# A change to a kernel

A Trainium2 kernel in Tile. Each change is traced through the code before it is run; then its result is given, and at the end why.

## The inputs

From the reference program:

~~~python
D_MODEL = 1024
BATCH = 1
SEQ = 512
DEPTH = 1
N_HEADS = 4
HEAD_DIM = D_MODEL // 8
MIX_W = N_HEADS * HEAD_DIM
N_BRANCH = 3
CHUNK = 64
GLA_RANK = 16
GLA_TAU = 16
CONV_K = 4
D_FF = 4 * D_MODEL
EPS = 1e-6
kernel_name = 'hybrid_mlstm_gla_gdn_block'
_first_inputs = setup_inputs
_narrow_inputs = setup_inputs
~~~

The reference program's inputs, by name, type and shape:

~~~text
x: float32 [1, 512, 1024]
w_in: float32 [1, 1024, 9248]
b_if: float32 [1, 8]
w_gla_lr: float32 [1, 16, 512]
b_gla: float32 [1, 512]
conv_gdn: float32 [1, 4, 1536]
a_log: float32 [1, 4]
dt_bias: float32 [1, 4]
g_norm_mix: float32 [1, 1024]
g_norm_mlp: float32 [1, 1024]
g_head_mlstm: float32 [1, 512]
g_head_gla: float32 [1, 512]
g_head_gdn: float32 [1, 512]
w_up: float32 [1, 3, 512, 1024]
w_out: float32 [1, 1024, 1024]
w_mlp_in: float32 [1, 1024, 4096]
w_mlp_out: float32 [1, 4096, 1024]
g_final: float32 [1024]
~~~

## The kernel

This version passes the check below. Parts that the changes do not touch are left out, as marked.

~~~python
from contextlib import ExitStack
import concourse.bass as bass
import concourse.tile as tile
from concourse import mybir
from concourse._compat import with_exitstack
F32 = mybir.dt.float32
F32R = mybir.dt.float32r
I32 = mybir.dt.int32
U8 = mybir.dt.uint8
AF = mybir.ActivationFunctionType
ALU = mybir.AluOpType
P = 128
D = 1024
S = 512
H = 4
NC = 4
MW = 512
DFF = 4096
EPS = 1e-6
NEG = -1.0e30
NSLOT = 47
SLOTN = 516
NTMP = 5
C_ID, C_M0, C_M1, C_SGN, C_LV, C_N = 0, 128, 256, 384, 385, 545
P_GMIX, P_GMLP, P_GM, P_GL, P_GD, P_BGLA, P_CONV, P_BIAS, P_ALOG, P_N = 0, 8, 16, 20, 24, 28, 32, 80, 81, 82
T_DK, T_DV, T_DQ, T_MQ, T_MK, T_LQ, T_LK, T_GATE = 0, 2, 4, 6, 8, 10, 12, 14
G_DZ, G_MV, G_MO, G_LV, G_LR = 0, 1, 2, 3, 4
class Stream:
    def __init__(self):
        self.t = 0.0
        self.done = {}
        self.sides = []
    def cost(self, us):
        self.t += us
    def mark(self, key, lat=2.0):
        self.done[key] = self.t + lat
    def add(self, gen):
        self.sides.append([gen, 0.0, None])
    def poll(self):
        again = True
        while again:
            again = False
            for sd in list(self.sides):
                gen, ready, need = sd
                if need is not None:
                    if not all(k in self.done for k in need):
                        continue
                    ready = sd[1] = max(ready, max(self.done[k] for k in need))
                    sd[2] = None
                if ready > self.t:
                    continue
                try:
                    y = next(gen)
                except StopIteration:
                    self.sides.remove(sd)
                    continue
                if isinstance(y, tuple):
                    sd[2] = y
                else:
                    sd[1] = self.t + y
                again = True
                break
    def drain(self, key):
        while key not in self.done:
            self.t += 0.5
            self.poll()
            assert self.sides or key in self.done, key
        self.t = max(self.t, self.done[key])
@with_exitstack
def hybrid_block(ctx, tc, x, w_cm, w_tm, w_sc, w_up, w_out, w_mi, w_mo, w_lr, prm, cst, g_fin, out, dbg=None):
    nc = tc.nc
    cp = ctx.enter_context(tc.tile_pool(name="cp", bufs=1))
    wp = ctx.enter_context(tc.tile_pool(name="wp", bufs=3))
    sp = ctx.enter_context(tc.tile_pool(name="sp", bufs=NSLOT))
    ep = ctx.enter_context(tc.tile_pool(name="ep", bufs=1))
    tp = ctx.enter_context(tc.tile_pool(name="tp", bufs=2))
    gp = ctx.enter_context(tc.tile_pool(name="gp", bufs=4, space=bass.MemoryType.PSUM))
    mp = ctx.enter_context(tc.tile_pool(name="mp", bufs=4, space=bass.MemoryType.PSUM))
    st = Stream()
    ctx.enter_context(tc.manual_schedule(engines={mybir.EngineType.PE}))
    def slot(name, dt=F32, n=S):
        return sp.tile([P, SLOTN], dt, name=name, tag="s")[:, :n]
    def tmp(name, dt=F32):
        return ep.tile([P, S], dt, name=name, tag="e", bufs=NTMP)
    def gps(name):
        return gp.tile([P, 512], F32, name=name, tag="g")
    def mps(name):
        return mp.tile([P, 512], F32, name=name, tag="m")
    def small(name, n, dt=F32, bufs=4):
        return tp.tile([P, n], dt, name=name, tag=f"t{n}", bufs=bufs)
    def h4(t):
        return t.rearrange("p (a b) -> p a b", a=4)
    def bc(col, n=P):
        return col.unsqueeze(2).broadcast_to([col.shape[0], col.shape[1], n])
    def blk(i, w=P):
        return slice(i * w, (i + 1) * w)
    def mm(o, a, b, start=True, stop=True):
        nc.tensor.matmul(o, a, b, start=start, stop=stop)
        st.cost(max(0.056, o.shape[-1] / 600.0))
    def tr(o, a, idn=None):
        nc.tensor.transpose(o, a, ident if idn is None else idn)
        st.cost(max(0.056, o.shape[-1] / 1200.0))
    def mm3(ps, ah, al, bh, bl, first, last):
        nc.tensor.matmul(ps, al, bh, start=first, stop=False)
        nc.tensor.matmul(ps, ah, bl, start=False, stop=False)
        nc.tensor.matmul(ps, ah, bh, start=False, stop=last)
        st.cost(3 * max(0.109, ps.shape[-1] / 2360.0))
    def rsqrt(o, v, n):
        i = small("rs_i", n, I32)
        t = small("rs_t", n)
        y = i.bitcast(F32)
        nc.vector.tensor_single_scalar(i, v.bitcast(I32), 1, op=ALU.logical_shift_right)
        nc.vector.tensor_scalar(i, i, -1.0, float(0x5F3759DF), op0=ALU.mult, op1=ALU.add)
        for k in range(3):
            nc.vector.tensor_mul(t, y, y)
            nc.vector.scalar_tensor_tensor(t, t, -0.5, v, op0=ALU.mult, op1=ALU.mult)
            nc.vector.scalar_tensor_tensor(o if k == 2 else y, t, 1.5, y, op0=ALU.add, op1=ALU.mult)
    cs = cp.tile([P, C_N], F32, name="cs")
    pr = cp.tile([P, P_N], F32, name="pr")
    nc.scalar.dma_start(cs[:, :C_LV], cst[:, :C_LV])
    nc.scalar.dma_start(pr, prm)
    ident = cs[:, C_ID:C_ID + P]
    ones = cp.tile([P, 1], F32, name="ones")
    nc.gpsimd.memset(ones, 1.0)
    xh = cp.tile([P, 8, S], F32R, name="uh", tag="uh")
    xl = cp.tile([P, 8, S], F32R, name="ul", tag="ul")
    def norm_tile(src, r, gcol, dh, dl, t, nm):
        for hf in range(2):
            un = tmp(f"{nm}n{t}{hf}")
            if hf == 0:
                nc.scalar.mul(un, src[hf], r)
            else:
                nc.vector.tensor_scalar_mul(un, src[hf], r)
            ps = mps(f"{nm}p{t}{hf}")
            for j in range(4):
                tr(ps[:, blk(j)], un[:, blk(j)])
            for j in range(4):
                k = hf * 4 + j
                g = pr[:, gcol + k:gcol + k + 1]
                nc.scalar.mul(dh[:, k, blk(t)], ps[:, blk(j)], g)
                nc.vector.scalar_tensor_tensor(dl[:, k, blk(t)], ps[:, blk(j)], g, dh[:, k, blk(t)].bitcast(F32),
                                               op0=ALU.mult, op1=ALU.subtract)
    def row_rstd(halves, nm):
        ss = small(nm + "ss", 2)
        for hf in range(2):
            sq = tmp(nm + "sq")
            nc.scalar.activation(sq, halves[hf], AF.Square, accum_out=ss[:, hf:hf + 1])
        v = small(nm + "v", 1)
        nc.vector.tensor_add(v, ss[:, 0:1], ss[:, 1:2])
        nc.vector.tensor_scalar(v, v, 1.0 / D, EPS, op0=ALU.mult, op1=ALU.add)
        r = small(nm + "r", 1)
        rsqrt(r, v, 1)
        return r
    rsc = tp.tile([P, 8, 32], F32, name="rsc", bufs=1)
    for t in range(4):
        xs = [slot(f"x{t}{hf}") for hf in range(2)]
        for hf in range(2):
            nc.sync.dma_start(xs[hf], x[blk(t), hf * 512:(hf + 1) * 512])
        if t == 0:
            nc.sync.dma_start(rsc, w_sc)
        r = row_rstd(xs, f"x{t}")
        norm_tile(xs, r, P_GMIX, xh, xl, t, "u")
    def load_w(src, name):
        a, b = src.shape[1], src.shape[2]
        r = wp.tile([P, a, b], F32, name=name + "r", tag="raw")
        nc.sync.dma_start(r, src)
        h_ = wp.tile([P, a, b], F32R, name=name + "h", tag="wh")
        l_ = wp.tile([P, a, b], F32R, name=name + "l", tag="wl")
        nc.scalar.copy(h_, r)
        nc.vector.tensor_sub(l_, r, h_.bitcast(F32))
        return h_, l_
    def load_w1(src, name):
        r = wp.tile([P, 512], F32, name=name + "r", tag="raw")
        nc.sync.dma_start(r, src)
        h_, l_ = slot(name + "h", F32R), slot(name + "l", F32R)
        nc.scalar.copy(h_, r)
        nc.vector.tensor_sub(l_, r, h_.bitcast(F32))
        return h_, l_
    def proj_cm(idx, name, evac):
        for j in range(2):
            wh, wl = load_w(w_cm[2 * idx + j], f"{name}{j}")
            ps = gps(f"{name}p{j}")
            for k in range(8):
                mm3(ps, wh[:, k], wl[:, k], xh[:, k], xl[:, k], k == 0, k == 7)
                st.poll()
            evac(j, ps)
        st.mark(name)
    def proj_tm(g, name, evac):
        pss = [gps(f"{name}p{t}") for t in range(4)]
        for half in range(2):
            for q in range(2):
                wh, wl = load_w(w_tm[g, 2 * half + q], f"{name}{half}{q}")
                for t in range(4):
                    for kk in range(2):
                        k = half * 4 + q * 2 + kk
                        mm3(pss[t], xh[:, k, blk(t)], xl[:, k, blk(t)], wh[:, kk], wl[:, kk], k == 0, k == 7)
                    if half and q:
                        evac(t, pss[t])
                    st.poll()
        st.mark(name)
    def silu_to(dst, ps, name):
        sg = tmp(name)
        nc.scalar.activation(sg, ps, AF.Sigmoid)
        nc.vector.tensor_mul(dst, sg, ps)
    def softplus_(yt, nm):
        e = tmp(nm + "e")
        nc.scalar.activation(e, yt, AF.Abs)
        nc.scalar.activation(e, e, AF.Exp, scale=-1.0)
        ln = tmp(nm + "ln")
        nc.scalar.activation(ln, e, AF.Ln, bias=1.0)
        w = tmp(nm + "w")
        nc.vector.tensor_scalar(w, e, 1.0, -1.0, op0=ALU.add, op1=ALU.add)
        nc.gpsimd.tensor_sub(e, e, w)
        nc.gpsimd.tensor_add(ln, ln, e)
        nc.vector.scalar_tensor_tensor(yt, yt, 0.0, ln, op0=ALU.max, op1=ALU.add)
    def branch_out(tok, gcol, nm, res):
        for h in range(4):
            ps = mps(f"{nm}o{h}")
            for c in range(4):
                tr(ps[:, blk(c)], tok[c][:, blk(h)])
            g = pr[:, gcol + h:gcol + h + 1]
            hh = slot(f"{nm}hh{h}", F32R)
            hl = slot(f"{nm}hl{h}", F32R)
            nc.scalar.mul(hh, ps, g)
            nc.vector.scalar_tensor_tensor(hl, ps, g, hh.bitcast(F32), op0=ALU.mult, op1=ALU.subtract)
            res.append((hh, hl))
            yield 0.5
        st.mark(nm, 1.5)
    wsh = wp.tile([P, 8, P], F32R, name="wsh", tag="wh")
    wsl = wp.tile([P, 8, P], F32R, name="wsl", tag="wl")
    nc.gpsimd.memset(wsh.bitcast(F32), 0.0)
    nc.gpsimd.memset(wsl.bitcast(F32), 0.0)
    for d0, s0, n in ((0, 0, 20), (32, 20, 4), (64, 24, 4), (96, 28, 4)):
        nc.scalar.copy(wsh[:, :, d0:d0 + n], rsc[:, :, s0:s0 + n])
        nc.vector.tensor_sub(wsl[:, :, d0:d0 + n], rsc[:, :, s0:s0 + n], wsh[:, :, d0:d0 + n].bitcast(F32))
    psc = gps("psc")
    for t in range(4):
        for k in range(8):
            mm3(psc[:, blk(t)], wsh[:, k], wsl[:, k], xh[:, k, blk(t)], xl[:, k, blk(t)], k == 0, k == 7)
    nc.scalar.dma_start(cs[:, C_LV:], cst[:, C_LV:])
    st.mark("sc")
    rows = slot("rows")
    col = cp.tile([P, 4, 4, 4], F32, name="col")
    b_c, B_c, a_c, lb_c = (col[:, :, g].rearrange("p c h -> p h c") for g in range(4))
    cw = cp.tile([P, 7, 16], F32, name="cw")
    def hc(i):
        return cw[:, i].rearrange("p (h c) -> p h c", h=4)
    NB, BETA, NBE, ENM, EKT, RK, RQ = range(7)
    bl = cp.tile([P, 16], F32, name="bl")
    ebl = cp.tile([P, 16], F32, name="ebl")
    eb = cp.tile([P, 16], F32, name="eb")
    scr = nc.dram_tensor("scr_rows", (12, S), F32, kind="Internal").ap()
    em = [[None, None] for _ in range(4)]
    def gen_scalars():
        yield ("sc",)
        nc.scalar.copy(rows, psc)
        y = tmp("scy")
        nc.vector.tensor_scalar(y, rows, pr[:, P_BIAS:P_BIAS + 1], cs[:, C_SGN:C_SGN + 1], op0=ALU.add, op1=ALU.mult)
        li = tmp("li")
        nc.vector.tensor_copy(li[64:68], y[64:68])
        softplus_(y, "sc")
        scl = small("scl", 1)
        nc.scalar.activation(scl, pr[:, P_ALOG:P_ALOG + 1], AF.Exp)
        nc.vector.tensor_scalar(y, y, scl, -1.0, op0=ALU.mult, op1=ALU.mult)
        csum = tmp("csum")
        nc.gpsimd.memset(csum, 0.0)
# ... lines 267 to 318 left out
        def f(j, ps):
            h = h0 + j
            w = lambda i: pr[:, P_CONV + (which * 4 + h) * 4 + i:P_CONV + (which * 4 + h) * 4 + i + 1]
            a = slot(f"cv{which}{h}")
            nc.scalar.mul(a, ps, w(3))
            for d in (1, 2, 3):
                nc.vector.scalar_tensor_tensor(a[:, d:], ps[:, :S - d], w(3 - d), a[:, d:], op0=ALU.mult, op1=ALU.add)
            sg = tmp("cvs")
            nc.scalar.activation(sg, a, AF.Sigmoid)
            nc.gpsimd.tensor_mul(a, a, sg)
            dst[h] = a
            st.mark(f"cv{which}{h}", 6.0)
# ... lines 331 to 341 left out
        v4 = small("v4", 4)
# ... lines 343 to 356 left out
    def gen_v(h):
        yield (f"cv2{h}", "cols")
        pv = mps(f"pv{h}")
        for c in range(4):
            tr(pv[:, blk(c)], vc[h][:, blk(c)])
        t = slot(f"bv{h}")
        nc.vector.tensor_mul(h4(t), h4(pv), bc(cw[:, BETA, blk(h, 4)]))
        bvh[h] = t
    ub = slot("ub")
    ub4 = ub.rearrange("p (c h t) -> p c h t", c=4, h=4)
    def gen_q(h):
        yield (f"cv0{h}", f"kn{h}")
        sq = tmp("sqq")
# ... lines 370 to 373 left out
        for u in range(2):
# ... lines 375 to 382 left out
            for i in range(4):
                sl = blk(i, 32)
                (nc.vector if u else nc.gpsimd).tensor_scalar_mul(ub4[sl, 2 * u:2 * u + 2, h, :], em[h][u][sl, :, 1, sl], -1.0)
        psq = mps(f"psq{h}")
        for c in range(4):
            mm(psq[:, c:c + 1], sq[:, blk(c)], ones)
        v4 = small("v4", 4)
        nc.vector.tensor_scalar_add(v4, psq[:, :4], EPS)
        rsqrt(cw[:, RQ, blk(h, 4)], v4, 4)
        nc.vector.tensor_scalar_mul(cw[:, RQ, blk(h, 4)], cw[:, RQ, blk(h, 4)], float(P) ** -0.5)
        st.mark(f"pg{h}", 2.0)
    dz = [None] * 4
    hdT = []
    def gen_gdn():
        yield tuple(f"pg{h}" for h in range(4))
        scu = nc.dram_tensor("scr_u", (4, 32, 16, 32), F32, kind="Internal").ap()
        scx = nc.dram_tensor("scr_x", (4, 16, 32, 32), F32, kind="Internal").ap()
        Z = tp.tile([64, 32, 32], F32, name="Z", bufs=1)
        nc.sync.dma_start(scu.rearrange("i s c t -> (i s) (c t)"), ub)
        for i in range(4):
            nc.sync.dma_start(Z[blk(i, 16)], scu[i].rearrange("s c t -> c s t"))
        Zf = Z.rearrange("p a b -> p (a b)")
        tm = tp.tile([64, 256], F32, name="tmU", bufs=1)
        for s in range(30, 0, -1):
            n = 31 - s
            t_ = tm[:, :s * n].rearrange("p (a b) -> p a b", a=s)
            nc.vector.tensor_mul(t_, Z[:, 0:s, s:s + 1].broadcast_to([64, s, n]), Z[:, s:s + 1, s + 1:].broadcast_to([64, s, n]))
            nc.vector.tensor_add(Z[:, 0:s, s + 1:], Z[:, 0:s, s + 1:], t_)
        nc.vector.memset(Zf[:, ::33], 1.0)
        nc.sync.dma_start(scx.rearrange("i c s t -> (i c) (s t)"), Zf)
        xb = slot("xb")
        for i in range(4):
            nc.sync.dma_start(xb[blk(i, 32)].rearrange("p (c t) -> p c t", c=16), scx[i].rearrange("c s t -> s c t"))
        xb4 = xb.rearrange("p (c h t) -> p c h t", c=4, h=4)
        xn = slot("xn")
        nc.vector.transpose(xn, xb)
        xn4 = xn.rearrange("p (c h t) -> p c h t", c=4, h=4)
        for h in range(4):
            for i in range(4):
                for u in range(2):
                    (nc.vector if u else nc.gpsimd).tensor_copy(em[h][u][blk(i, 32), :, 1, blk(i, 32)], xb4[blk(i, 32), 2 * u:2 * u + 2, h, :])
        yield 42.0
        pY = mps("pY")
        for c in range(4):
            for h in range(4):
                o = blk(c * 4 + h, 32)
                for i in (0, 2):
                    mm(pY[blk(i + 1, 32), o], em[h][c // 2][blk(i, 32), c % 2, 1, blk(i + 1, 32)], xn4[blk(i, 32), c, h, :])
        Yt = slot("Yt")
        for i in (1, 3):
            nc.vector.tensor_scalar_mul(Yt[blk(i, 32)], pY[blk(i, 32)], -1.0)
        yield 2.5
        pZ = mps("pZ")
        pT = mps("pT")
        for c in range(4):
            for h in range(4):
# ... lines 439 to 456 left out
        for half in range(2):
# ... lines 458 to 463 left out
        for half in range(2):
# ... lines 465 to 475 left out
        for c in range(4):
# ... lines 477 to 526 left out
            for h in range(4):
                nc.vector.scalar_tensor_tensor(dz[c][:, blk(h)], o_[:, blk(h)], f4[:, h:h + 1], dz[c][:, blk(h)], op0=ALU.mult, op1=ALU.mult)
            hd.append(dz[c])
            if dbg is not None:
                nc.sync.dma_start(dbg["hd"][blk(c)], hd[c])
            yield 0.6
        yield 6.0
        yield from branch_out(hd, P_GD, "hd", hdT)
    for h in range(4):
        st.add(gen_k(h))
        st.add(gen_v(h))
        st.add(gen_q(h))
    st.add(gen_gdn())
    for i in range(2):
        proj_cm(T_DK + i, f"dk{i}", conv_evac(1, kc, 2 * i))
        proj_cm(T_DQ + i, f"dq{i}", conv_evac(0, qc, 2 * i))
        proj_cm(T_DV + i, f"dv{i}", conv_evac(2, vc, 2 * i))
    mq, mk = [None] * 4, [None] * 4
    def keep(dst, h0, nm, scale=None):
        def f(j, ps):
            t = slot(f"{nm}{h0 + j}")
            if scale is None:
                nc.scalar.copy(t, ps)
            else:
                nc.scalar.mul(t, ps, scale)
            dst[h0 + j] = t
        return f
    mv, smo = [None] * 4, [None] * 4
    def mv_evac(t, ps):
        v = slot(f"mv{t}", n=516).rearrange("p (h d) -> p h d", h=4)
        nc.vector.memset(v[:, :, P:P + 1], 1.0)
        nc.scalar.copy(v[:, :, :P], h4(ps))
        mv[t] = v
    hmT = []
    def gen_mlstm(h):
        yield ("mv", "mo", f"mk{h // 2}", "cols") + ((f"mqk{h - 1}",) if h else ())
        nm = ep.tile([P, S], F32, name=f"nm{h}", tag="nm", bufs=3)
        nc.gpsimd.dma_start(nm, scr[8 + h].partition_broadcast(P))
        md = ep.tile([P, S], F32, name=f"md{h}", tag="nm", bufs=3)
        nc.gpsimd.tensor_add(h4(md), h4(nm), cs[:, C_M0:C_M0 + P].rearrange("p (o b) -> p o b", o=1).broadcast_to([P, 4, P]))
        yield 4.0
        pt = []
        for j in range(4):
            e = ep.tile([P, S], F32, name=f"me{h}{j}", tag="me", bufs=5)
            bias = a_c[:, h, j:j + 1]
            nc.scalar.activation(e[:, blk(j)], md[:, blk(j)], AF.Exp, bias=bias)
            if j < 3:
                nc.scalar.activation(e[:, (j + 1) * P:], nm[:, (j + 1) * P:], AF.Exp, bias=bias)
            pq = mps(f"mqk{h}{j}")
            mm(pq[:, j * P:], mk[h][:, blk(j)], mq[h][:, j * P:])
            nc.vector.tensor_mul(e[:, j * P:], e[:, j * P:], pq[:, j * P:])
            pt.append(e)
            yield 1.0
        st.mark(f"mqk{h}", 0.0)
        yield 1.0
        for t2 in range(2):
            pn = mps(f"mn{h}{t2}")
            n2 = pn[:, :2 * (P + 1)].rearrange("p (t d) -> p t d", t=2)
            for tt in range(2):
                t = 2 * t2 + tt
                for j in range(t + 1):
                    mm(n2[:, tt], pt[j][:, blk(t)], mv[j][:, h, :], start=(j == 0), stop=(j == t))
            den = n2[:, :, P]
            d2 = small("d2", 2)
            nc.vector.tensor_scalar_mul(d2, den, -1.0)
            nc.vector.tensor_max(d2, d2, den)
            nc.vector.tensor_max(d2, d2, cw[:, ENM, h * 4 + 2 * t2:h * 4 + 2 * t2 + 2])
            r2 = small("r2", 2)
            nc.vector.reciprocal(r2, d2)
            for tt in range(2):
                t = 2 * t2 + tt
                nc.vector.scalar_tensor_tensor(smo[t][:, blk(h)], n2[:, tt, :P], r2[:, tt:tt + 1], smo[t][:, blk(h)], op0=ALU.mult, op1=ALU.mult)
            yield 0.5
        st.mark(f"mn{h}", 1.0)
    def gen_mfin():
        yield tuple(f"mn{h}" for h in range(4))
        hm = smo
        for t in range(4):
            ss = small("sso", 4)
            for h in range(4):
                sq = small("sqk", P)
                nc.scalar.activation(sq, hm[t][:, blk(h)], AF.Square, accum_out=ss[:, h:h + 1])
            v4 = small("v4", 4)
            nc.vector.tensor_scalar(v4, ss, 1.0 / P, EPS, op0=ALU.mult, op1=ALU.add)
            f4 = small("f4", 4)
            rsqrt(f4, v4, 4)
            nc.gpsimd.tensor_mul(h4(hm[t]), h4(hm[t]), bc(f4))
            if dbg is not None:
                nc.sync.dma_start(dbg["hm"][blk(t)], hm[t])
        yield 10.0
        yield from branch_out(hm, P_GM, "hm", hmT)
    for h in range(4):
        st.add(gen_mlstm(h))
    st.add(gen_mfin())
    def smo_evac(t, ps):
        smo[t] = slot(f"smo{t}")
        nc.scalar.activation(smo[t], ps, AF.Sigmoid)
    def dz_evac(t, ps):
        dz[t] = slot(f"dz{t}")
        silu_to(dz[t], ps, "dzs")
    proj_tm(G_MV, "mv", mv_evac)
    proj_tm(G_MO, "mo", smo_evac)
    proj_tm(G_DZ, "dz", dz_evac)
    for i in range(2):
        proj_cm(T_MQ + i, f"mq{i}", keep(mq, 2 * i, "mqs", float(P) ** -0.5))
        proj_cm(T_MK + i, f"mk{i}", keep(mk, 2 * i, "mks"))
    lq, lk, lv, lr = [None] * 4, [None] * 4, [None] * 4, [None] * 4
    lsum = cp.tile([P, 16], F32, name="lsum")
    elt = cp.tile([P, 16], F32, name="elt")
    lAT, lqe, lkt = [None] * 4, [None] * 4, [None] * 4
    hlT = []
    lrw = slot("lrw")
    def lmask(i):
        m = cs[:, C_LV + i * 32:C_LV + (i + 1) * 32].bitcast(U8)
        return m.rearrange("p (o b) -> p o b", o=1).broadcast_to([P, 4, P])
    def gen_gla(h):
        yield ("lv", f"lk{h // 2}") + ((f"la{h - 1}",) if h else ())
        if h == 0:
            nc.gpsimd.memset(lrw, 0.0)
            nc.sync.dma_start(lrw[4:20, :], w_lr)
            yield 3.0
        pz = mps(f"pz{h}")
        mm(pz, lrw[:, blk(h)], rows)
        yb = tmp(f"lb{h}")
        nc.vector.tensor_scalar(yb, pz, pr[:, P_BGLA + h:P_BGLA + h + 1], -1.0, op0=ALU.add, op1=ALU.mult)
        softplus_(yb, "lg")
        nc.vector.tensor_scalar_mul(yb, yb, -1.0 / 16.0)
        b = ep.tile([P, S], F32, name=f"lbs{h}", tag="nm", bufs=3)
# ... lines 655 to 680 left out
        for li_, L in enumerate((64, 32, 16, 8, 4, 2, 1)):
# ... lines 682 to 684 left out
            w = ep.tile([P, S], F32, name=f"lw{h}", tag="me", bufs=5)
# ... lines 686 to 744 left out
    yt, yh, yl = [None] * 8, [None] * 8, [None] * 8
    def merge(bi, n, hT, key):
        for dp in range(4):
            sgs = [None, None]
            def gate_evac(j, ps):
                sgs[j] = slot(f"sg{n}{dp}{j}")
                nc.scalar.activation(sgs[j], ps, AF.Sigmoid)
            proj_cm(T_GATE + n * 4 + dp, f"gt{n}{dp}", gate_evac)
            if dp == 0:
                st.drain(key)
            uh, ul = load_w(w_up[n, dp], f"ups{n}{dp}")
            for j in range(2):
                d = dp * 2 + j
                ps = gps(f"upp{n}{d}")
                for k in range(4):
                    mm3(ps, uh[:, k, blk(j)], ul[:, k, blk(j)], hT[k][0], hT[k][1], k == 0, k == 3)
                    st.poll()
                sg = sgs[j]
                nc.vector.tensor_mul(sg, sg, ps)
                if bi == 0:
                    yt[d] = sg
                elif bi == 1:
                    nc.gpsimd.tensor_add(yt[d], yt[d], sg)
                else:
                    nc.vector.tensor_add(yt[d], yt[d], sg)
                    yh[d] = slot(f"yh{d}", F32R)
                    yl[d] = slot(f"yl{d}", F32R)
                    nc.scalar.copy(yh[d], yt[d])
                    nc.vector.tensor_sub(yl[d], yt[d], yh[d].bitcast(F32))
    merge(0, 0, hmT, "hm")
    def lv_evac(t, ps):
        lv[t] = slot(f"lv{t}")
        nc.scalar.copy(lv[t], ps)
    def lr_evac(t, ps):
        lr[t] = slot(f"lr{t}")
        silu_to(lr[t], ps, "lrs")
    for h in range(4):
        st.add(gen_gla(h))
    st.add(gen_lfin())
    proj_tm(G_LV, "lv", lv_evac)
    for i in range(2):
        proj_cm(T_LQ + i, f"lq{i}", keep(lq, 2 * i, "lqs", float(P) ** -0.5))
        proj_cm(T_LK + i, f"lk{i}", keep(lk, 2 * i, "lks"))
    merge(1, 2, hdT, "hd")
    proj_tm(G_LR, "lr", lr_evac)
    merge(2, 1, hlT, "hl")
    x2 = [[None, None] for _ in range(4)]
    for hf in range(2):
        for t in range(4):
            x2[t][hf] = slot(f"x2{t}{hf}")
            nc.sync.dma_start(x2[t][hf], x[blk(t), blk(hf, 512)])
        ws = []
        for k in range(8):
            ws.append(load_w1(w_out[hf, k], f"wo{hf}{k}"))
        for t in range(4):
            ps = gps(f"wo{hf}{t}")
            for k in range(8):
                mm3(ps, yh[k][:, blk(t)], yl[k][:, blk(t)], ws[k][0], ws[k][1], k == 0, k == 7)
                st.poll()
            nc.vector.tensor_add(x2[t][hf], x2[t][hf], ps)
            if hf:
                st.mark(f"x2{t}", 0.8)
    uh2 = cp.tile([P, 8, S], F32R, name="uh2", tag="uh")
    ul2 = cp.tile([P, 8, S], F32R, name="ul2", tag="ul")
    for t in range(4):
        r = row_rstd(x2[t], f"y{t}")
        norm_tile(x2[t], r, P_GMLP, uh2, ul2, t, "v")
    NG = 8
    for g in range(NG):
        hs_ = []
        for i in range(2):
            for j in range(2):
                wh, wl = load_w(w_mi[g * 4 + i * 2 + j], f"mi{g}{i}{j}")
                ps = gps(f"mip{g}{i}{j}")
                for k in range(8):
                    mm3(ps, wh[:, k], wl[:, k], uh2[:, k], ul2[:, k], k == 0, k == 7)
                rl = tmp("rl")
                nc.scalar.activation(rl, ps, AF.Relu)
                a_h = slot("ah", F32R)
                a_l = slot("al", F32R)
                nc.scalar.activation(a_h, rl, AF.Square)
                nc.vector.tensor_mul(rl, rl, rl)
                nc.vector.tensor_sub(a_l, rl, a_h.bitcast(F32))
                hs_.append((a_h, a_l))
        last = g == NG - 1
        wts = []
        for hf in range(2):
            w_ = []
            for i in range(2):
                if last:
                    w_ += [load_w1(w_mo[g, hf, i, :, kk], f"mo{g}{hf}{i}{kk}") for kk in range(2)]
                else:
                    wh, wl = load_w(w_mo[g, hf, i], f"mo{g}{hf}{i}")
                    w_ += [(wh[:, kk], wl[:, kk]) for kk in range(2)]
            wts.append(w_)
        for t, hf in ([(t, hf) for t in range(4) for hf in range(2)] if last else [(t, hf) for hf in range(2) for t in range(4)]):
            ps = gps(f"mop{g}{t}{hf}")
            for k in range(4):
                mm3(ps, hs_[k][0][:, blk(t)], hs_[k][1][:, blk(t)], wts[hf][k][0], wts[hf][k][1], k == 0, k == 3)
            nc.vector.tensor_add(x2[t][hf], x2[t][hf], ps)
    gf = [slot(f"gf{hf}") for hf in range(2)]
    for hf in range(2):
        nc.sync.dma_start(gf[hf], g_fin[blk(hf, 512)].partition_broadcast(P))
    for t in range(4):
        r = row_rstd(x2[t], f"z{t}")
        for hf in range(2):
            nc.vector.scalar_tensor_tensor(x2[t][hf], x2[t][hf], r, gf[hf], op0=ALU.mult, op1=ALU.mult)
            nc.sync.dma_start(out[blk(t), blk(hf, 512)], x2[t][hf])
_INS = ['x', 'w_cm', 'w_tm', 'w_sc', 'w_up', 'w_out', 'w_mi', 'w_mo', 'w_lr', 'prm', 'cst', 'g_fin']
def _consts():
    import numpy as np
    c = np.zeros((P, C_N), np.float32)
    i = np.arange(P)
    c[:, C_ID:C_ID + P] = np.eye(P)
    s, t = i[:, None], i[None, :]
    c[:, C_M0:C_M0 + P] = np.where(t >= s, 0.0, NEG)
    c[:, C_M1:C_M1 + P] = np.where(t > s, 0.0, NEG)
    lv = np.zeros((P, 5, P), np.uint8)
    for n, L in enumerate((8, 4, 2, 1)):
        same = (s // (2 * L)) == (t // (2 * L))
        lv[:, n] = same & (s % (2 * L) < L) & (t % (2 * L) >= L)
    c[:, C_LV:C_LV + 160] = lv.reshape(P, 640).view(np.float32)
    c[:, C_SGN] = 1.0
    c[32:36, C_SGN] = -1.0
    c[96:100, C_SGN] = -1.0
    return c
def _layout(inp):
    import numpy as np
    f = lambda n: np.asarray(inp[n])
    w = f('w_in')[0]
    o = dict(mq=0, mk=512, mv=1024, mo=1536, mi=2048, mf=2052, lq=2056, lk=2568, lv=3080, lr=3592, llr=4104,
             dq=4120, dk=4632, dv=5144, dz=5656, db=6168, da=6172, gates=6176)
    cm = lambda c0, n: w[:, c0:c0 + n].reshape(8, P, n // P, P).transpose(2, 1, 0, 3)
    w_cm = np.concatenate([cm(o[k], MW) for k in ('dk', 'dv', 'dq', 'mq', 'mk', 'lq', 'lk')] + [cm(o['gates'], 3 * D)])
    w_tm = np.stack([w[:, o[k]:o[k] + MW].reshape(4, 2, P, MW).transpose(0, 2, 1, 3) for k in ('dz', 'mv', 'mo', 'lv', 'lr')])
    sc = np.concatenate([w[:, o['da']:o['da'] + 4], w[:, o['llr']:o['llr'] + 16], w[:, o['mf']:o['mf'] + 4],
                         w[:, o['mi']:o['mi'] + 4], w[:, o['db']:o['db'] + 4]], axis=1)
    w_sc = sc.reshape(8, P, 32).transpose(1, 0, 2)
    w_up = f('w_up')[0].reshape(3, 4, P, 4, 256).transpose(0, 3, 2, 1, 4)
    w_out = f('w_out')[0].reshape(8, P, 2, 512).transpose(2, 0, 1, 3)
    w_mi = f('w_mlp_in')[0].reshape(8, P, 32, P).transpose(2, 1, 0, 3)
    w_mo = f('w_mlp_out')[0].reshape(8, 2, 2, P, 2, 512).transpose(0, 4, 1, 3, 2, 5)
    p = np.zeros((P, P_N), np.float32)
    p[:, P_GMIX:P_GMIX + 8] = f('g_norm_mix')[0].reshape(8, P).T
    p[:, P_GMLP:P_GMLP + 8] = f('g_norm_mlp')[0].reshape(8, P).T
    p[:, P_GM:P_GM + 4] = f('g_head_mlstm')[0].reshape(4, P).T
    p[:, P_GL:P_GL + 4] = f('g_head_gla')[0].reshape(4, P).T
    p[:, P_GD:P_GD + 4] = f('g_head_gdn')[0].reshape(4, P).T
    p[:, P_BGLA:P_BGLA + 4] = f('b_gla')[0].reshape(4, P).T
    p[:, P_CONV:P_CONV + 48] = f('conv_gdn')[0].reshape(4, 12, P).transpose(2, 1, 0).reshape(P, 48)
    p[0:4, P_BIAS] = f('dt_bias')[0]
    p[32:36, P_BIAS] = f('b_if')[0, 4:]
    p[64:68, P_BIAS] = f('b_if')[0, :4]
    p[0:4, P_ALOG] = f('a_log')[0]
    d = dict(x=f('x')[0], w_cm=w_cm, w_tm=w_tm, w_sc=w_sc, w_up=w_up, w_out=w_out, w_mi=w_mi, w_mo=w_mo,
             w_lr=f('w_gla_lr')[0], prm=p, cst=_consts(), g_fin=f('g_final'))
    return {k: np.ascontiguousarray(v) for k, v in d.items()}
def kernel(**inputs):
    import concourse.bacc as bacc
    from concourse.bass_utils import run_bass_kernel_spmd
    nc = bacc.Bacc("TRN2", target_bir_lowering=False, num_devices=1)
    lay = _layout(inputs)
    arrays, args = {}, []
    for name in _INS:
        a = lay[name]
        arrays[f"in_{name}_dram"] = a
        args.append(nc.dram_tensor(f"in_{name}_dram", a.shape, mybir.dt.from_np(a.dtype), kind="ExternalInput").ap())
    o = nc.dram_tensor("out_0_dram", (S, D), F32, kind="ExternalOutput").ap()
    with tile.TileContext(nc) as tc:
        hybrid_block(tc, *args, o)
    r = run_bass_kernel_spmd(nc, [arrays], core_ids=[0])
    return r.results[0]["out_0_dram"].reshape(1, S, D)
~~~

## The check

Each version is built for the chip and then run in the instruction-level simulator with its race detector on. The run must end, and the outputs must be finite and agree with the reference within bounds. A version can fail by a data race, a semaphore race, a deadlock, NaN or inf, wrong values, a read of memory that it has not written, or a refusal by the build. The simulator fills memory that was never written with NaN and refuses most reads of bytes that still belong to an earlier tile. Tile gives a tile its slot at its first write; tiles of one tag take their slots in the order in which the code first writes them, while other ready work may be reordered; a deadlock over slots is found when the kernel is built. The race detector takes semaphore waits and drains, with what follows from them, as order. Queue order serves between TensorE's matmuls and transposes, except in the row-tile case below; on another engine it does not order a compute instruction's write after an earlier compute instruction's read, whatever the distance. It also counts as data races, when nothing orders them, two engines on one PSUM bank and 32-partition quadrant, reads included; two matmuls from different row tiles of one tiling mode into one bank and quadrant; and two Pool instructions in which different Q7 cores both read or both write the same 16 partitions, the cores being counted from each operand's start partition. A wait on an engine's compute instruction covers its earlier compute instructions. Most reads of SBUF or PSUM bytes last written under another tensor's name are refused, padding included.

## Change 1, to the kernel above

~~~diff
--- before.py
+++ after.py
@@ -67,7 +67,7 @@
             assert self.sides or key in self.done, key
         self.t = max(self.t, self.done[key])
 @with_exitstack
-def hybrid_block(ctx, tc, x, w_cm, w_tm, w_sc, w_up, w_out, w_mi, w_mo, w_lr, prm, cst, g_fin, out, dbg=None):
+def hybrid_block(ctx, tc, xT, w_cm, w_tm, w_sc, w_up, w_out, w_mi, w_mo, w_lr, prm, cst, g_fin, out, dbg=None):
     nc = tc.nc
     cp = ctx.enter_context(tc.tile_pool(name="cp", bufs=1))
     wp = ctx.enter_context(tc.tile_pool(name="wp", bufs=3))
@@ -124,42 +124,40 @@
     nc.gpsimd.memset(ones, 1.0)
     xh = cp.tile([P, 8, S], F32R, name="uh", tag="uh")
     xl = cp.tile([P, 8, S], F32R, name="ul", tag="ul")
-    def norm_tile(src, r, gcol, dh, dl, t, nm):
-        for hf in range(2):
-            un = tmp(f"{nm}n{t}{hf}")
-            if hf == 0:
-                nc.scalar.mul(un, src[hf], r)
-            else:
-                nc.vector.tensor_scalar_mul(un, src[hf], r)
-            ps = mps(f"{nm}p{t}{hf}")
-            for j in range(4):
-                tr(ps[:, blk(j)], un[:, blk(j)])
-            for j in range(4):
-                k = hf * 4 + j
-                g = pr[:, gcol + k:gcol + k + 1]
-                nc.scalar.mul(dh[:, k, blk(t)], ps[:, blk(j)], g)
-                nc.vector.scalar_tensor_tensor(dl[:, k, blk(t)], ps[:, blk(j)], g, dh[:, k, blk(t)].bitcast(F32),
-                                               op0=ALU.mult, op1=ALU.subtract)
-    def row_rstd(halves, nm):
-        ss = small(nm + "ss", 2)
-        for hf in range(2):
-            sq = tmp(nm + "sq")
-            nc.scalar.activation(sq, halves[hf], AF.Square, accum_out=ss[:, hf:hf + 1])
-        v = small(nm + "v", 1)
-        nc.vector.tensor_add(v, ss[:, 0:1], ss[:, 1:2])
+    xk, vh, vl = [], [], []
+    rsc = tp.tile([P, 8, 32], F32, name="rsc", bufs=1)
+    onem = slot("onem", n=P)
+    nc.gpsimd.memset(onem, 1.0)
+    def token_sums(pss, sq, k):
+        for t in range(4):
+            mm(pss[:, t * 8 + k:t * 8 + k + 1], sq[:, blk(t)], ones)
+    pss = mps("pss")
+    rc = cp.tile([P, 4], F32, name="rc")
+    def gen_u():
+        for k in range(8):
+            yield (f"x{k}",)
+            sq = tmp(f"xsq{k}")
+            nc.scalar.activation(sq, xk[k], AF.Square)
+            token_sums(pss, sq, k)
+        v = small("v4", 4)
+        nc.vector.reduce_sum(v, pss[:, :32].rearrange("p (t k) -> p t k", t=4), axis=mybir.AxisListType.X)
         nc.vector.tensor_scalar(v, v, 1.0 / D, EPS, op0=ALU.mult, op1=ALU.add)
-        r = small(nm + "r", 1)
-        rsqrt(r, v, 1)
-        return r
-    rsc = tp.tile([P, 8, 32], F32, name="rsc", bufs=1)
-    for t in range(4):
-        xs = [slot(f"x{t}{hf}") for hf in range(2)]
-        for hf in range(2):
-            nc.sync.dma_start(xs[hf], x[blk(t), hf * 512:(hf + 1) * 512])
-        if t == 0:
-            nc.sync.dma_start(rsc, w_sc)
-        r = row_rstd(xs, f"x{t}")
-        norm_tile(xs, r, P_GMIX, xh, xl, t, "u")
+        rsqrt(rc, v, 4)
+        dg = tmp("dg")
+        for t in range(4):
+            nc.vector.tensor_scalar_mul(dg[:, blk(t)], ident, rc[:, t:t + 1])
+        yield 3.0
+        prb = mps("prb")
+        for t in range(4):
+            mm(prb[:, blk(t)], onem, dg[:, blk(t)])
+        rb = slot("rb")
+        nc.scalar.copy(rb, prb)
+        for k in range(8):
+            uf = tmp(f"uf{k}")
+            nc.vector.scalar_tensor_tensor(uf, xk[k], pr[:, P_GMIX + k:P_GMIX + k + 1], rb, op0=ALU.mult, op1=ALU.mult)
+            nc.scalar.copy(xh[:, k], uf)
+            nc.vector.tensor_sub(xl[:, k], uf, xh[:, k].bitcast(F32))
+        st.mark("u")
     def load_w(src, name):
         a, b = src.shape[1], src.shape[2]
         r = wp.tile([P, a, b], F32, name=name + "r", tag="raw")
@@ -185,11 +183,21 @@
                 st.poll()
             evac(j, ps)
         st.mark(name)
-    def proj_tm(g, name, evac):
+    def proj_tm(g, name, evac, first=False):
         pss = [gps(f"{name}p{t}") for t in range(4)]
         for half in range(2):
             for q in range(2):
                 wh, wl = load_w(w_tm[g, 2 * half + q], f"{name}{half}{q}")
+                if first:
+                    for kk in range(2):
+                        k = half * 4 + q * 2 + kk
+                        for t in range(4):
+                            mm3(pss[t], vh[k][:, blk(t)], vl[k][:, blk(t)], wh[:, kk], wl[:, kk], k == 0, k == 7)
+                            if k == 7:
+                                evac(t, pss[t])
+                        st.mark(f"x{k}", 0.0)
+                        st.poll()
+                    continue
                 for t in range(4):
                     for kk in range(2):
                         k = half * 4 + q * 2 + kk
@@ -226,6 +234,26 @@
             res.append((hh, hl))
             yield 0.5
         st.mark(nm, 1.5)
+    mv, smo = [None] * 4, [None] * 4
+    def mv_evac(t, ps):
+        v = slot(f"mv{t}", n=516).rearrange("p (h d) -> p h d", h=4)
+        nc.vector.memset(v[:, :, P:P + 1], 1.0)
+        nc.scalar.mul(v[:, :, :P], h4(ps), rc[:, t:t + 1])
+        mv[t] = v
+    for k in range(8):
+        x_ = slot(f"xk{k}")
+        nc.sync.dma_start(x_, xT[k])
+        g = pr[:, P_GMIX + k:P_GMIX + k + 1]
+        h_, l_ = slot(f"vh{k}", F32R), slot(f"vl{k}", F32R)
+        nc.scalar.mul(h_, x_, g)
+        nc.vector.scalar_tensor_tensor(l_, x_, g, h_.bitcast(F32), op0=ALU.mult, op1=ALU.subtract)
+        xk.append(x_)
+        vh.append(h_)
+        vl.append(l_)
+    nc.sync.dma_start(rsc, w_sc)
+    st.add(gen_u())
+    proj_tm(G_MV, "mv", mv_evac, first=True)
+    st.drain("u")
     wsh = wp.tile([P, 8, P], F32R, name="wsh", tag="wh")
     wsl = wp.tile([P, 8, P], F32R, name="wsl", tag="wl")
     nc.gpsimd.memset(wsh.bitcast(F32), 0.0)
@@ -234,9 +262,9 @@
         nc.scalar.copy(wsh[:, :, d0:d0 + n], rsc[:, :, s0:s0 + n])
         nc.vector.tensor_sub(wsl[:, :, d0:d0 + n], rsc[:, :, s0:s0 + n], wsh[:, :, d0:d0 + n].bitcast(F32))
     psc = gps("psc")
-    for t in range(4):
-        for k in range(8):
-            mm3(psc[:, blk(t)], wsh[:, k], wsl[:, k], xh[:, k, blk(t)], xl[:, k, blk(t)], k == 0, k == 7)
+    for k in range(8):
+        mm3(psc, wsh[:, k], wsl[:, k], xh[:, k], xl[:, k], k == 0, k == 7)
+        st.poll()
     nc.scalar.dma_start(cs[:, C_LV:], cst[:, C_LV:])
     st.mark("sc")
     rows = slot("rows")
@@ -403,12 +431,15 @@
             nc.sync.dma_start(Z[blk(i, 16)], scu[i].rearrange("s c t -> c s t"))
         Zf = Z.rearrange("p a b -> p (a b)")
         tm = tp.tile([64, 256], F32, name="tmU", bufs=1)
+        low = tc.high_priority(offset=-2500)
+        low.__enter__()
         for s in range(30, 0, -1):
             n = 31 - s
             t_ = tm[:, :s * n].rearrange("p (a b) -> p a b", a=s)
             nc.vector.tensor_mul(t_, Z[:, 0:s, s:s + 1].broadcast_to([64, s, n]), Z[:, s:s + 1, s + 1:].broadcast_to([64, s, n]))
             nc.vector.tensor_add(Z[:, 0:s, s + 1:], Z[:, 0:s, s + 1:], t_)
         nc.vector.memset(Zf[:, ::33], 1.0)
+        low.__exit__(None, None, None)
         nc.sync.dma_start(scx.rearrange("i c s t -> (i c) (s t)"), Zf)
         xb = slot("xb")
         for i in range(4):
@@ -551,12 +582,6 @@
                 nc.scalar.mul(t, ps, scale)
             dst[h0 + j] = t
         return f
-    mv, smo = [None] * 4, [None] * 4
-    def mv_evac(t, ps):
-        v = slot(f"mv{t}", n=516).rearrange("p (h d) -> p h d", h=4)
-        nc.vector.memset(v[:, :, P:P + 1], 1.0)
-        nc.scalar.copy(v[:, :, :P], h4(ps))
-        mv[t] = v
     hmT = []
     def gen_mlstm(h):
         yield ("mv", "mo", f"mk{h // 2}", "cols") + ((f"mqk{h - 1}",) if h else ())
@@ -613,7 +638,7 @@
             nc.gpsimd.tensor_mul(h4(hm[t]), h4(hm[t]), bc(f4))
             if dbg is not None:
                 nc.sync.dma_start(dbg["hm"][blk(t)], hm[t])
-        yield 10.0
+        yield 18.0
         yield from branch_out(hm, P_GM, "hm", hmT)
     for h in range(4):
         st.add(gen_mlstm(h))
@@ -624,7 +649,6 @@
     def dz_evac(t, ps):
         dz[t] = slot(f"dz{t}")
         silu_to(dz[t], ps, "dzs")
-    proj_tm(G_MV, "mv", mv_evac)
     proj_tm(G_MO, "mo", smo_evac)
     proj_tm(G_DZ, "dz", dz_evac)
     for i in range(2):
@@ -788,44 +812,68 @@
     merge(1, 2, hdT, "hd")
     proj_tm(G_LR, "lr", lr_evac)
     merge(2, 1, hlT, "hl")
-    x2 = [[None, None] for _ in range(4)]
-    for hf in range(2):
-        for t in range(4):
-            x2[t][hf] = slot(f"x2{t}{hf}")
-            nc.sync.dma_start(x2[t][hf], x[blk(t), blk(hf, 512)])
-        ws = []
-        for k in range(8):
-            ws.append(load_w1(w_out[hf, k], f"wo{hf}{k}"))
-        for t in range(4):
-            ps = gps(f"wo{hf}{t}")
-            for k in range(8):
-                mm3(ps, yh[k][:, blk(t)], yl[k][:, blk(t)], ws[k][0], ws[k][1], k == 0, k == 7)
-                st.poll()
-            nc.vector.tensor_add(x2[t][hf], x2[t][hf], ps)
-            if hf:
-                st.mark(f"x2{t}", 0.8)
+    x2T = [None] * 8
     uh2 = cp.tile([P, 8, S], F32R, name="uh2", tag="uh")
     ul2 = cp.tile([P, 8, S], F32R, name="ul2", tag="ul")
-    for t in range(4):
-        r = row_rstd(x2[t], f"y{t}")
-        norm_tile(x2[t], r, P_GMLP, uh2, ul2, t, "v")
+    x2 = [[None, None] for _ in range(4)]
+    pss2 = mps("pss2")
+    r2c = cp.tile([P, 4], F32, name="r2c")
+    def gen_x2():
+        for d in range(8):
+            yield (f"x2T{d}",)
+            sq = tmp(f"x2sq{d}")
+            nc.scalar.activation(sq, x2T[d], AF.Square)
+            yield 2.0
+            token_sums(pss2, sq, d)
+            if d % 4 == 3:
+                hf = d // 4
+                for t in range(4):
+                    ps = mps(f"x2p{t}{hf}")
+                    for j in range(4):
+                        tr(ps[:, blk(j)], x2T[4 * hf + j][:, blk(t)])
+                    x2[t][hf] = slot(f"x2{t}{hf}")
+                    nc.scalar.copy(x2[t][hf], ps)
+                    yield 0.5
+        v = small("v4", 4)
+        nc.vector.reduce_sum(v, pss2[:, :32].rearrange("p (t k) -> p t k", t=4), axis=mybir.AxisListType.X)
+        nc.vector.tensor_scalar(v, v, 1.0 / D, EPS, op0=ALU.mult, op1=ALU.add)
+        nc.vector.reciprocal(r2c, v)
+        st.mark("r2c")
+    st.add(gen_x2())
+    for d in range(8):
+        wh, wl = load_w(w_out[d], f"wo{d}")
+        xr = tmp(f"xr{d}")
+        nc.sync.dma_start(xr, xT[d])
+        ps = gps(f"wop{d}")
+        for k in range(8):
+            mm3(ps, wh[:, k], wl[:, k], yh[k], yl[k], k == 0, k == 7)
+            st.poll()
+        x2T[d] = slot(f"x2T{d}")
+        nc.vector.tensor_add(x2T[d], xr, ps)
+        g = pr[:, P_GMLP + d:P_GMLP + d + 1]
+        nc.scalar.mul(uh2[:, d], x2T[d], g)
+        nc.vector.scalar_tensor_tensor(ul2[:, d], x2T[d], g, uh2[:, d].bitcast(F32), op0=ALU.mult, op1=ALU.subtract)
+        st.mark(f"x2T{d}", 1.0)
     NG = 8
-    for g in range(NG):
+    gf = [None, None]
+    def mlp_in(g):
         hs_ = []
-        for i in range(2):
-            for j in range(2):
-                wh, wl = load_w(w_mi[g * 4 + i * 2 + j], f"mi{g}{i}{j}")
-                ps = gps(f"mip{g}{i}{j}")
-                for k in range(8):
-                    mm3(ps, wh[:, k], wl[:, k], uh2[:, k], ul2[:, k], k == 0, k == 7)
-                rl = tmp("rl")
-                nc.scalar.activation(rl, ps, AF.Relu)
-                a_h = slot("ah", F32R)
-                a_l = slot("al", F32R)
-                nc.scalar.activation(a_h, rl, AF.Square)
-                nc.vector.tensor_mul(rl, rl, rl)
-                nc.vector.tensor_sub(a_l, rl, a_h.bitcast(F32))
-                hs_.append((a_h, a_l))
+        for i in range(4):
+            wh, wl = load_w(w_mi[g * 4 + i], f"mi{g}{i}")
+            ps = gps(f"mip{g}{i}")
+            for k in range(8):
+                mm3(ps, wh[:, k], wl[:, k], uh2[:, k], ul2[:, k], k == 0, k == 7)
+                st.poll()
+            rl = tmp("rl")
+            nc.scalar.activation(rl, ps, AF.Relu)
+            a_h = slot("ah", F32R)
+            a_l = slot("al", F32R)
+            nc.scalar.activation(a_h, rl, AF.Square)
+            nc.vector.tensor_mul(rl, rl, rl)
+            nc.vector.tensor_sub(a_l, rl, a_h.bitcast(F32))
+            hs_.append((a_h, a_l))
+        return hs_
+    def mlp_out(g, hs_):
         last = g == NG - 1
         wts = []
         for hf in range(2):
@@ -841,16 +889,35 @@
             ps = gps(f"mop{g}{t}{hf}")
             for k in range(4):
                 mm3(ps, hs_[k][0][:, blk(t)], hs_[k][1][:, blk(t)], wts[hf][k][0], wts[hf][k][1], k == 0, k == 3)
-            nc.vector.tensor_add(x2[t][hf], x2[t][hf], ps)
-    gf = [slot(f"gf{hf}") for hf in range(2)]
-    for hf in range(2):
-        nc.sync.dma_start(gf[hf], g_fin[blk(hf, 512)].partition_broadcast(P))
-    for t in range(4):
-        r = row_rstd(x2[t], f"z{t}")
+            nc.vector.scalar_tensor_tensor(x2[t][hf], ps, r2c[:, t:t + 1], x2[t][hf], op0=ALU.mult, op1=ALU.add)
+            if last and hf:
+                finish(t)
+    def finish(t):
+        ss = small("fss", 2)
+        for hf in range(2):
+            sq = tmp("fsq")
+            nc.scalar.activation(sq, x2[t][hf], AF.Square, accum_out=ss[:, hf:hf + 1])
+        v = small("fv", 1)
+        nc.vector.tensor_add(v, ss[:, 0:1], ss[:, 1:2])
+        nc.vector.tensor_scalar(v, v, 1.0 / D, EPS, op0=ALU.mult, op1=ALU.add)
+        r = small("fr", 1)
+        rsqrt(r, v, 1)
         for hf in range(2):
             nc.vector.scalar_tensor_tensor(x2[t][hf], x2[t][hf], r, gf[hf], op0=ALU.mult, op1=ALU.mult)
             nc.sync.dma_start(out[blk(t), blk(hf, 512)], x2[t][hf])
-_INS = ['x', 'w_cm', 'w_tm', 'w_sc', 'w_up', 'w_out', 'w_mi', 'w_mo', 'w_lr', 'prm', 'cst', 'g_fin']
+    prev = mlp_in(0)
+    for g in range(1, NG):
+        cur = mlp_in(g)
+        if g == 1:
+            st.drain("r2c")
+        if g == NG - 1:
+            gf = [slot(f"gf{hf}") for hf in range(2)]
+            for hf in range(2):
+                nc.sync.dma_start(gf[hf], g_fin[blk(hf, 512)].partition_broadcast(P))
+        mlp_out(g - 1, prev)
+        prev = cur
+    mlp_out(NG - 1, prev)
+_INS = ['xT', 'w_cm', 'w_tm', 'w_sc', 'w_up', 'w_out', 'w_mi', 'w_mo', 'w_lr', 'prm', 'cst', 'g_fin']
 def _consts():
     import numpy as np
     c = np.zeros((P, C_N), np.float32)
@@ -881,7 +948,7 @@
                          w[:, o['mi']:o['mi'] + 4], w[:, o['db']:o['db'] + 4]], axis=1)
     w_sc = sc.reshape(8, P, 32).transpose(1, 0, 2)
     w_up = f('w_up')[0].reshape(3, 4, P, 4, 256).transpose(0, 3, 2, 1, 4)
-    w_out = f('w_out')[0].reshape(8, P, 2, 512).transpose(2, 0, 1, 3)
+    w_out = f('w_out')[0].reshape(8, P, 8, P).transpose(2, 1, 0, 3)
     w_mi = f('w_mlp_in')[0].reshape(8, P, 32, P).transpose(2, 1, 0, 3)
     w_mo = f('w_mlp_out')[0].reshape(8, 2, 2, P, 2, 512).transpose(0, 4, 1, 3, 2, 5)
     p = np.zeros((P, P_N), np.float32)
@@ -896,7 +963,7 @@
     p[32:36, P_BIAS] = f('b_if')[0, 4:]
     p[64:68, P_BIAS] = f('b_if')[0, :4]
     p[0:4, P_ALOG] = f('a_log')[0]
-    d = dict(x=f('x')[0], w_cm=w_cm, w_tm=w_tm, w_sc=w_sc, w_up=w_up, w_out=w_out, w_mi=w_mi, w_mo=w_mo,
+    d = dict(xT=f('x')[0].T.reshape(8, P, S), w_cm=w_cm, w_tm=w_tm, w_sc=w_sc, w_up=w_up, w_out=w_out, w_mi=w_mi, w_mo=w_mo,
              w_lr=f('w_gla_lr')[0], prm=p, cst=_consts(), g_fin=f('g_final'))
     return {k: np.ascontiguousarray(v) for k, v in d.items()}
 def kernel(**inputs):
~~~

### Trace

1. The diff, hunk by hunk.
 - Signature: `x` becomes `xT`, laid out `[8, P, S]`.
 - `norm_tile` and `row_rstd` go. New are `onem` (tag "s"), `token_sums`, `pss` (tag "m"), `rc` `[P, 4]` in `cp`, and `gen_u`, which writes `rc`, `rb`, `xh` and `xl`.
 - `proj_tm` gets `first`, a k-outer loop over `vh`/`vl` that evacuates at `k == 7`.
 - `mv_evac` moves up and scales by `rc[:, t:t + 1]`. Eight `xk`, `vh` and `vl` slots are filled. `gen_u` is added, the mv projection runs first, then `st.drain("u")`.
 - `psc` becomes one 512-column group per k.
 - `gen_gdn` gets a lower priority around the Z loop. The `gen_mfin` delay is 18.0. The old mv projection goes.
 - The output projection becomes channel-major: `x2T`, `pss2`, `r2c`, `gen_x2`.
 - The MLP splits into `mlp_in`, `mlp_out` and `finish`. Host layouts of `w_out` and `xT` change.

2. Host layouts. `x.T.reshape(8, P, S)` gives `xT[k]` as channels k·128 to k·128+127 by 512 tokens. `slot(f"xk{k}")` is `[P, 512]`, so the DMA shapes agree. `w_out.reshape(8, P, 8, P).transpose(2, 1, 0, 3)` gives `[d, p, k, col]`, so `load_w(w_out[d])` yields `[P, 8, P]`, the same 4 KiB per partition as `w_cm`. `wh[:, k]` is stationary and `yh[k]` `[P, 512]` moving, giving output channels by tokens. This is consistent.

3. Slots at the start. `onem` 1, `xk` 8, `vh` 8, `vl` 8, then `mv` 4 and `rb` 1 make 30, under 47. `slot(f"mv{t}", n=516)` matches SLOTN 516. There is no slot pressure here.

4. `gen_u`, first trip. After `k = 0`, `st.mark("x0", 0.0)` and `st.poll()` resume it at `yield ("x0",)`. It then writes `sq` and runs `token_sums(pss, sq, 0)`, which writes columns 0, 8, 16 and 24 of `pss`. Each is a `[P,128]` by `[P,1]` matmul with start and stop both true. Does a later start in the same bank spoil earlier columns? The Trainium skill's PSUM page says such a matmul clears the written bits and not the data, and no column accumulates, so earlier sums stay. For k = 7 the columns are 7, 15, 23 and 31. `pss[:, :32]`, viewed as t by k, covers exactly the 32 columns written.

5. The broadcast. `dg` block t is `ident` times `rc[:, t]`. `onem` transposed times that gives `rc` of each token in every row, so `prb` is the row broadcast of the rstd. `rb` copies it and `uf = xk * g * rb`. The arithmetic is right. The question left is when `rc` is written against all its readers.

6. Writer of `rc`. The only write is `rsqrt(rc, v, 4)`, after the loop `for k in range(8): yield (f"x{k}",)`. So `gen_u` cannot reach it before the key "x7" is in `st.done`. The method `poll` tests `if not all(k in self.done for k in need): continue`, and `done` is set only by `mark`.

7. Readers of `rc`. Besides `gen_u` itself there is `nc.scalar.mul(v[:, :, :P], h4(ps), rc[:, t:t + 1])` in `mv_evac`. It is called from `proj_tm(G_MV, "mv", mv_evac, first=True)`.

8. `proj_tm` with `first`, trips by hand.
 - half 0, q 0, kk 0: k = 0. Four `mm3` run, no evac, then mark "x0" and poll.
 - half 1, q 0, kk 0: k = 4. Four `mm3`, no evac, mark "x4", poll. `gen_u` may advance to its wait on "x5".
 - half 1, q 1, kk 0: k = 6, mark "x6", poll. `gen_u` issues the squares and sums for 6 at the furthest, then waits on "x7".
 - half 1, q 1, kk 1: k = 7. For t = 0, `mm3(pss[0], ...)`, then `if k == 7: evac(t, pss[t])` calls `mv_evac(0, ...)` at once. The same follows for t = 1, 2 and 3. Only after the t loop come `st.mark(f"x{k}", 0.0)` and `st.poll()`.
 So all four reads of `rc` are emitted while "x7" is absent and `gen_u` is suspended.

9. Could another path mark "x7" earlier, or write `rc` before this? The printed marks so far are "x0" to "x6" only. `st.cost` advances `t` and marks nothing. Neither `mm3` nor `mv_evac` polls. There is no memset of `rc`; the line `rc = cp.tile([P, 4], F32, name="rc")` only declares it. `st.drain("u")` comes after `proj_tm` returns, too late for these four calls.

10. Could the scheduler move the read after the write? Dependencies are tracked from the order of the trace. A read traced before the write makes the later `rsqrt` a write after a read, held behind `nc.scalar.mul`. Manual schedule covers only the PE queue, and reordering elsewhere must respect this edge. So the scale operand is bytes of a tile with no earlier writer, on every schedule.

11. What those bytes are. `rc` gets its place at its first write, and none precedes the read. The read is then of never-written memory, refused or NaN-filled. Either way the origin is a read without a write, met before `mv` is consumed by any matmul.

12. Remaining places, briefly. The `psc` change puts one group of 24 matmuls in one bank, `start` only at k = 0, 512 fp32 columns, exactly one bank. This is well formed.

13. `gen_x2`. "x2T{d}" is marked after `x2T[d]` is set. The transposes at d = 3 and d = 7 read tiles 0 to 3 and 4 to 7, all written by then. `st.drain("r2c")` stands before the first `mlp_out`, so `r2c` and all eight `x2` tiles are written before their readers. This is the protection that `rc` lacks. `r2c = 1/v` is the square of the rstd, which suits relu squared with the factor taken out.

14. `uh2` and `ul2` take the "uh" and "ul" slots at their first writes, after the last projection that reads `xh` and `xl` in `merge(2, 1, ...)`. `gf` is rebound in the enclosing function at g = 7, before `finish` runs from `mlp_out(7, ...)`, so the closure sees tiles.

15. `gen_gdn`, `gen_gla`, `gen_k`, `gen_lfin`, `gen_q` and `gen_scalars` are partly left out; nothing above rests on them. The priority change around the Z loop adds no access.

16. Weighing. The read of `rc` in `mv_evac` before `rsqrt(rc, v, 4)` is certain on every schedule and lies in the first projection, ahead of anything else. The forecast is a failure as a read of memory that was never written.

Verdict before the run: it reads memory that it has not written, or goes out of bounds (chance of passing: 3 in 100).

### Result

The version read memory that it had not written, or went out of bounds.

~~~text
RuntimeError: Attempt to read data for sbuf tensor rc_90 (id: 13) accessed memory that's uninitialized
~~~

## Trying a fix

Step 8 of the trace found it: the message's `rc_90` is the tile `rc`, whose column `mv_evac` reads at `k == 7`, before `rsqrt(rc, v, 4)` is traced. The four evacuations must follow the mark of "x7" and its poll.

~~~diff
--- before.py
+++ after.py
@@ -194,8 +194,9 @@
                         for t in range(4):
                             mm3(pss[t], vh[k][:, blk(t)], vl[k][:, blk(t)], wh[:, kk], wl[:, kk], k == 0, k == 7)
-                            if k == 7:
-                                evac(t, pss[t])
                         st.mark(f"x{k}", 0.0)
                         st.poll()
+                    if half and q:
+                        for t in range(4):
+                            evac(t, pss[t])
                     continue
                 for t in range(4):
~~~

The mark of "x7" has latency 0.0, so its poll carries `gen_u` through `rsqrt` to `yield 3.0` before any evacuation. The four `pss` banks are tag "g", while the sums use tag "m", so no slot cycle arises. Evacuation adds no cost to `Stream`, so later polls keep their places. The remaining risk is a second fault in the large rewrite after the first projection, which the early stop would have hidden. Chance of passing: 86 in 100.

The patched version passed the check.

The patched version passed, which confirms the cause and the forecast; it was not run on a chip. The patch cures the fault: all four evacuations are traced after the write of `rc`. It gives up only their place between the k = 7 matmuls. It rests on the latency 0.0 of the mark and on `gen_u` having no timed yield before `rsqrt`; no drain enforces this. No other printed place needs the mend.

## Why change 1 failed

The rule is the check's ban on reading memory that was never written. Tile takes dependencies from the order in which the code is traced, so a read traced ahead of the only write gets no wait on that write.

The kernel before the change used a plain `nc.scalar.copy` in `mv_evac`, on products of `xh` and `xl` already normalised, so no such operand existed.

A chip would be harmed too, by the code (not run): `mv` would be scaled by whatever bytes `rc` held, and nothing rewrites it.

The trace in hindsight. The forecast was right, by the real cause. Step 8 decided it, with steps 6 and 9, and these hold.

Step 1 is wrong in one phrase: `psc` is not one group per k but a single accumulation group over all eight k, as step 12 has it. Recounted: 30 slots in step 3, 32 columns of `pss` in step 4, 24 matmuls in step 12, all as stated.

Step 11 left open whether the read is refused or met as NaN; the result settles it as a refused read. The pass of the patched version also bears out, in the simulator, the steps that closed `pss`, `psc`, `x2T` and `r2c`. Step 15 rested nothing on left-out lines.

To carry over. When generators are resumed by marks and polls, and an evacuation gains an operand that such a generator writes, check that the mark which releases the writer, and the poll or drain that runs it, are traced before the evacuation; a drain after the whole projection is too late.
